# A change to a kernel

A Trainium2 kernel in Tile. Each change is traced through the code before it is run; then its result is given, and at the end why.

## The inputs

From the reference program:

~~~python
D_MODEL = 1024
BATCH = 1
SEQ = 512
DEPTH = 1
HQ_A = 8
HKV_A = 2
DH_A = 64
WINDOW = 128
BLOCK_A = 128
H_B = 4
DK_B = 128
DV_B = 256
GK_RANK = 16
GATE_NORMALIZER = 16.0
CHUNK_B = 64
SUB_B = 16
D_FF = 2816
CONV_W = 3
EPS = 1e-6
QA_W = HQ_A * DH_A
KVA_W = HKV_A * DH_A
QKB_W = H_B * DK_B
VB_W = H_B * DV_B
SPLITS = (QA_W, KVA_W, KVA_W, QKB_W, QKB_W, VB_W, VB_W, GK_RANK, D_MODEL, D_MODEL)
IN_W = QA_W + 2 * KVA_W + 2 * QKB_W + 2 * VB_W + GK_RANK + 2 * D_MODEL
kernel_name = "hybrid_swa_sink_gla_convffn"
_drawn_inputs = setup_inputs
def setup_inputs(seed: int = 0) -> dict:
    key = jax.random.key(seed)
    ks = jax.random.split(key, 17)
    nrm = lambda k, shape, scale: jax.random.normal(k, shape, jnp.float32) * scale
    return {
        "x": nrm(ks[0], (BATCH, SEQ, D_MODEL), 1.0),
        "ln_mix_g": 1.0 + nrm(ks[1], (DEPTH, D_MODEL), 0.05),
        "w_in": nrm(ks[2], (DEPTH, D_MODEL, IN_W), D_MODEL ** -0.5),
        "q_norm_g": 1.0 + nrm(ks[3], (DEPTH, DH_A), 0.05),
        "k_norm_g": 1.0 + nrm(ks[4], (DEPTH, DH_A), 0.05),
        "sinks": nrm(ks[5], (DEPTH, HQ_A), 1.0),
        "w_gk_up": nrm(ks[6], (DEPTH, GK_RANK, QKB_W), GK_RANK ** -0.5),
        "b_gk": nrm(ks[7], (DEPTH, QKB_W), 0.1),
        "gla_norm_g": 1.0 + nrm(ks[8], (DEPTH, DV_B), 0.05),
        "w_branch_a": nrm(ks[9], (DEPTH, QA_W, D_MODEL), QA_W ** -0.5),
        "w_branch_b": nrm(ks[10], (DEPTH, VB_W, D_MODEL), VB_W ** -0.5),
        "w_out": nrm(ks[11], (DEPTH, D_MODEL, D_MODEL), D_MODEL ** -0.5),
        "ln_ffn_g": 1.0 + nrm(ks[12], (DEPTH, D_MODEL), 0.05),
        "w_ffn_in": nrm(ks[13], (DEPTH, D_MODEL, 2 * D_FF), D_MODEL ** -0.5),
        "conv_w": nrm(ks[14], (DEPTH, CONV_W, D_FF), CONV_W ** -0.5),
        "conv_b": nrm(ks[15], (DEPTH, D_FF), 0.02),
        "w_ffn_out": nrm(ks[16], (DEPTH, D_FF, D_MODEL), D_FF ** -0.5),
    }
def setup_inputs(seed=0):
    import zlib
    import numpy as np
    out = dict(_drawn_inputs(seed))
    spreads = {}
    factors = {'q_norm_g': 8.0,
     'k_norm_g': 8.0,
     'sinks': 63.576,
     'b_gk': 3.686,
     'gla_norm_g': 3.405,
     'conv_b': 5.548}
    for name, (base, spread) in spreads.items():
        noise = np.random.default_rng([zlib.crc32(name.encode()), seed]).standard_normal(out[name].shape)
        drawn = base * np.exp(spread * noise) if base else spread * noise
        out[name] = jnp.asarray(drawn.astype(out[name].dtype))
    for name, factor in factors.items():
        out[name] = (out[name] * factor).astype(out[name].dtype)
    return out
~~~

## The kernel

This version passes the check below. Parts that the changes do not touch are left out, as marked.

~~~python
from contextlib import ExitStack, contextmanager
import concourse.bass as bass
import concourse.tile as tile
from concourse import mybir
from concourse.masks import make_identity
from concourse._compat import with_exitstack
F32 = mybir.dt.float32
F32R = mybir.dt.float32r
U32 = mybir.dt.uint32
AF = mybir.ActivationFunctionType
ALU = mybir.AluOpType
AX = mybir.AxisListType.X
P = 128
S = 512
D = 1024
NB = S // P
KT = D // P
HQ, HKV, DH = 8, 2, 64
HB, DK, DV = 4, 128, 256
RANK = 16
FF = 2816
NF = FF // P
EPS = 1e-6
O_QA, O_KA, O_QB, O_KB, O_VB, O_RB, O_GK, O_GA, O_GB = 0, 512, 768, 1280, 1792, 2816, 3840, 3856, 4880
STAGES = (32, 8, 2, 1)
NEG = -1.0e30
@with_exitstack
def hybrid_trunk(ctx: ExitStack, tc: tile.TileContext, x, ln_mix_g, w_in, q_norm_g, k_norm_g, sinks, w_gk_up,
                 b_gk, gla_norm_g, w_branch_a, w_branch_b, w_out, ln_ffn_g, w_ffn_in, conv_w, conv_b, w_ffn_out,
                 out):
    nc = tc.nc
    x, out = x[0], out[0]
    w_in, w_a, w_b, w_o, w_fi, w_fo = (w[0] for w in (w_in, w_branch_a, w_branch_b, w_out, w_ffn_in, w_ffn_out))
    const = ctx.enter_context(tc.tile_pool(name="const", bufs=1))
    wpool = ctx.enter_context(tc.tile_pool(name="wpool", bufs=1))
    apool = ctx.enter_context(tc.tile_pool(name="apool", bufs=1))
    tpool = ctx.enter_context(tc.tile_pool(name="tpool", bufs=1))
    psum = ctx.enter_context(tc.tile_pool(name="psum", bufs=1, space=bass.MemoryType.PSUM))
    uid = [0]
    def nm(s):
        uid[0] += 1
        return f"{s}_{uid[0]}"
    def ctile(shape, name, dt=F32):
        return const.tile(shape, dt, tag=name, name=name)
    def slot(name, dt=F32):
        return apool.tile([P, 2048], dt, tag="slot", name=nm(name), bufs=10)
    def tmp(shape, name, dt=F32):
        n = 1
        for d in shape[1:]:
            n *= d
        tag, size, bufs = ("t0", 16, 12) if n <= 16 else ("t2", 514, 8) if n <= 514 else ("t4", 1040, 3)
        t = tpool.tile([P, size], dt, tag=tag, name=nm(name), bufs=bufs)[0:shape[0], 0:n]
        if len(shape) == 4:
            return t.rearrange("p (a b c) -> p a b c", a=shape[1], b=shape[2])
        return v3(t, shape[1]) if len(shape) == 3 else t
    def bank(name="ps"):
        return psum.tile([P, 512], F32, tag="ps", name=nm(name), bufs=8)
    def v3(ap, a):
        return ap.rearrange("p (a b) -> p a b", a=a)
    def order(ins):
        return tc.keep_in_program_order(ins)
    def matmul(ps, lhsT, rhs, start, stop):
        order(nc.tensor.matmul(ps, lhsT, rhs, start=start, stop=stop))
    tabled = []
    def lookup(out, src, func, **kw):
        ins = nc.scalar.activation(out, src, func, **kw).ins
        if tabled:
            tc.add_manual_dep(ins, tabled[-1], mybir.DependencyInfo(
                mybir.DependencyClass.NoSync, mybir.DependencyReason.DATA), reason="lookup")
        tabled.append(ins.name)
    def transpose(ps, src, idn):
        order(nc.tensor.transpose(ps, src, idn))
    @contextmanager
    def in_order():
        traced = nc.cur_bb.bb.instructions
        first = len(traced)
        yield
        prev = {}
        for ins in traced[first:]:
            if ins.engine in prev:
                tc.add_manual_dep(ins, prev[ins.engine], mybir.DependencyInfo(
                    mybir.DependencyClass.NoSync, mybir.DependencyReason.DATA), reason="in_order")
            prev[ins.engine] = ins.name
    clock, streams, done = [0.0], [], set()
    def step(s):
        try:
            s[0] = clock[0] + next(s[1])
        except StopIteration:
            streams.remove(s)
    def tick(us):
        clock[0] += us
        for s in list(streams):
            if s[0] <= clock[0]:
                step(s)
    def spawn(gen):
        streams.append([clock[0], gen])
        return streams[-1]
    def drain(s):
        while s in streams:
            step(s)
# ... lines 101 to 115 left out
    def fill(n):
        for _ in range(n):
            matmul(warm[:, 0:P], ident, ident, True, True)
# ... lines 119 to 121 left out
    R_CW, R_CB, R_BG, R_GN, R_Q, R_K, NR = 0, 66, 88, 92, 94, 95, 96
    prm = ctile([P, NR], "prm")
    sink = ctile([P, HQ], "sink")
    mask = {}
    def load_params():
        rows = tmp([P, P], "prm_rows")
        nc.sync.dma_start(rows[R_CW:R_CB, :], conv_w[0].rearrange("w (j p) -> (w j) p", p=P))
        nc.sync.dma_start(rows[R_CB:R_BG, :], conv_b[0].rearrange("(j p) -> j p", p=P))
        nc.sync.dma_start(rows[R_BG:R_GN, :], b_gk[0].rearrange("(j p) -> j p", p=P))
        nc.sync.dma_start(rows[R_GN:R_Q, :], gla_norm_g[0].rearrange("(j p) -> j p", p=P))
        for i in range(2):
            nc.sync.dma_start(rows[R_Q:R_K, i * DH:(i + 1) * DH], q_norm_g)
            nc.sync.dma_start(rows[R_K:NR, i * DH:(i + 1) * DH], k_norm_g)
        nc.sync.dma_start(sink, sinks.broadcast_to([P, HQ]))
        return rows
    def params(rows):
        ps = bank()
        transpose(ps[:, 0:NR], rows[0:NR, :], ident[0:NR, 0:NR])
        nc.vector.tensor_copy(prm, ps[:, 0:NR])
        nc.vector.tensor_scalar_mul(prm[:, R_Q:R_K], prm[:, R_Q:R_K], DH ** -0.5)
# ... lines 142 to 154 left out
        for L in STAGES:
# ... lines 156 to 165 left out
        mask.update(low=low, upp=upp, slow=slow)
    units, chunks = [], []
    def unit(loads, shape):
        units.append((loads, shape, []))
        return len(units) - 1
    def chunk(u, sl, shape, mm):
        chunks.append((u, sl, shape, mm))
    loaded = {}
    def load(u):
        if u in loaded or u >= len(units):
            return
        loads, shape, _ = units[u]
        n = shape[0] * shape[1]
        t = wpool.tile([P, 2048], F32, tag="raw", name=nm("raw"), bufs=3)[:, :n]
        t = t.rearrange("p (a b) -> p a b", a=shape[0])
        for dst, src in loads:
            nc.sync.dma_start(t[:, :, dst[0]:dst[1]], src)
        loaded[u] = t
    split, o1 = {}, []
    def do_split(i):
        if i not in split and i < len(chunks):
            run(split_steps(i))
    def split_steps(i):
        u, sl, shape, _ = chunks[i]
        for uu in range(u, u + 3 if i > 1 else 2):
            load(uu)
        n = shape[0] * shape[1]
        src = loaded[u][:, sl[0], sl[1]]
        if i in o1:
            t = slot("wo1", F32R)
            h, l = t[:, 0:n], t[:, D:D + n]
        else:
            h = wpool.tile([P, 1088], F32R, tag="wh", name=nm("wh"), bufs=4)[:, :n]
            l = wpool.tile([P, 1088], F32R, tag="wl", name=nm("wl"), bufs=4)[:, :n]
        split[i] = h, l = [t.rearrange("p (a b) -> p a b", a=shape[0]) for t in (h, l)]
        half = shape[0] // 2 if i < 2 else shape[0]
        for k in range(0, shape[0], half):
            k = slice(k, k + half)
            if i == 0:
                nc.vector.tensor_copy(h[:, k], src[:, k])
            else:
                nc.scalar.copy(h[:, k], src[:, k])
            nc.vector.tensor_sub(l[:, k], src[:, k], h[:, k].bitcast(F32))
            yield
    def mm3(ps, lh, ll, rh, rl, first, last):
        matmul(ps, lh, rh, first, False)
        matmul(ps, lh, rl, False, False)
        matmul(ps, ll, rh, False, last)
    def rstd(ss, n, scale, name, r=None):
        t = tmp([P, n], name + "_v")
        nc.vector.tensor_scalar(t, ss, scale, EPS, ALU.mult, ALU.add)
        r = tmp([P, n], name + "_r") if r is None else r
        nc.gpsimd.tensor_tensor(r, t, neghalf[:, 0:n], ALU.pow)
        return r
    def act_pair(tag):
        h = apool.tile([P, KT, S], F32R, tag=tag + "h", name=nm(tag + "h"), bufs=1)
        l = apool.tile([P, KT, S], F32R, tag=tag + "l", name=nm(tag + "l"), bufs=1)
        return h, l
    def norm(src, gain, out):
        ss = tmp([P, 1], "nss")
        nc.scalar.activation(out, src, AF.Square, accum_out=ss)
        r = rstd(ss, 1, 1.0 / D, "n")
        nc.vector.scalar_tensor_tensor(out, src, r, gain, ALU.mult, ALU.mult)
    def mix_steps(b):
        tok = slice(b * P, (b + 1) * P)
        pss = [bank() for _ in range(2)]
        tiles = [(k, pss[k // 4][:, k % 4 * P:(k % 4 + 1) * P], mix_g[:, k:k + 1]) for k in range(KT)]
        for k, ps, _ in tiles:
            transpose(ps, xt[b][:, k * P:(k + 1) * P], ident)
        yield
        for ks in tiles[:4], tiles[4:]:
# ... lines 237 to 239 left out
            for k, ps, g in ks:
                nc.vector.scalar_tensor_tensor(hT[1][:, k, tok], ps, g, hT[0][:, k, tok].bitcast(F32), ALU.mult,
                                               ALU.subtract)
            yield
    def mix_norm(b):
        ss, sq = tmp([P, 1], "nss"), tmp([P, D], "t4a")
        if b == 2:
            nc.vector.scalar_tensor_tensor(sq, xt[b], 1.0, xt[b], ALU.mult, ALU.mult, accum_out=ss)
        else:
            nc.scalar.activation(sq, xt[b], AF.Square, accum_out=ss)
        rstd(ss, 1, 1.0 / D, "n", r_col[:, b:b + 1])
    def transpose_steps(h, H, L, b):
        pss = [bank() for _ in range(2)]
        dst = [(slice(None), slice(4 * half, 4 * half + 4), slice(b * P, (b + 1) * P)) for half in range(2)]
        for half, ps in enumerate(pss):
            for i in range(4):
                k = 4 * half + i
                transpose(ps[:, i * P:(i + 1) * P], h[:, k * P:(k + 1) * P], ident)
        yield
        for d, ps in zip(dst, pss):
            nc.scalar.copy(H[d], v3(ps, 4))
            yield
        for d, ps in zip(dst, pss):
            nc.vector.tensor_sub(L[d], v3(ps, 4), H[d].bitcast(F32))
            yield
    def run(steps):
        for _ in steps:
            pass
    hT = act_pair("act")
    st = {}
    def tok_major(act, key, ncols, kts, first, last, evac):
        def mm(i):
            H, L = act()
            if first:
                st[key] = [bank() for _ in range(NB)]
            wh, wl = split[i]
            for j, k in enumerate(kts):
                for b in range(NB):
                    sl = (slice(None), k, slice(b * P, (b + 1) * P))
                    f, l_ = first and j == 0, last and j == len(kts) - 1
                    ps = st[key][b][:, 0:ncols]
                    mm3(ps, H[sl], L[sl], wh[:, j, :], wl[:, j, :], f, l_)
                    if l_:
                        evac(b, ps)
                    tick(3 * ncols / 2400)
            if last:
                done.add(key)
        return mm
    def col_major(act, kt, evac, ncol=1, toks=None):
        def mm(i):
            H, L = act()
            wh, wl = split[i]
            for c in range(ncol):
                ps = bank()
                for t0, t1 in toks or ((0, S),):
                    for k in range(kt):
                        w = slice(c * P, (c + 1) * P)
                        mm3(ps[:, t0:t1], wh[:, k, w], wl[:, k, w], H[:, k, t0:t1], L[:, k, t0:t1], k == 0,
                            k == kt - 1)
                        if k == kt - 1 and t1 == S:
                            evac(c, ps)
                        tick(3 * (t1 - t0) / 2400)
        return mm
    def win(c0, c1, k0=0, k1=KT, w=w_in):
        return w.rearrange("(k p) c -> p k c", p=P)[:, k0:k1, c0:c1]
    act_h = lambda: hT
    zk = slot("zk")[:, 0:NB * 272].rearrange("p (a b) -> p a b", a=NB)
    for u2 in range(2):
        u = unit([((0, 256), win(O_KA, O_QB, 4 * u2, 4 * u2 + 4)),
                  ((256, 272), win(O_GK, O_GA, 4 * u2, 4 * u2 + 4))], (4, 272))
        chunk(u, (slice(0, 4), slice(0, 272)), (4, 272), None)
    def kvg(b, half, parts=(0, 1, 2)):
        if (half, parts[0]) == (0, 0):
            st["kvg", b] = bank()[:, 0:272]
        for part in parts:
            act, w = hT[part == 2], split[half][part == 1]
            for k in range(4):
                matmul(st["kvg", b], act[:, 4 * half + k, b * P:(b + 1) * P], w[:, k, :], half + part + k == 0,
                       half + part + k == 6)
    def kvg_out(b):
        nc.scalar.mul(zk[:, b, :], st["kvg", b], r_col[:, b:b + 1])
    def tok_group(act, key, w, c0, evac):
        for u2 in range(2):
            u = unit([((0, 512), win(c0, c0 + 512, 4 * u2, 4 * u2 + 4, w))], (4, 512))
            for c in range(2):
                k0 = 4 * u2 + 2 * c
                chunk(u, (slice(2 * c, 2 * c + 2), slice(0, 512)), (2, 512),
                      tok_major(act, key, 512, (k0, k0 + 1), k0 == 0, k0 == 6, evac))
    def col_group(act, w, c0, ntile, evac):
        for j in range(0, ntile, 2):
            u = unit([((0, 256), win(c0 + j * P, c0 + (j + 2) * P, 0, KT, w))], (KT, 256))
            for c in range(2):
                chunk(u, (slice(0, KT), slice(c * P, (c + 1) * P)), (KT, P),
                      col_major(act, KT, lambda _, ps, j=j + c: evac(j, ps)))
    zqs = []
    def zq(b):
        if not zqs:
            zqs.append(v3(slot("zq"), NB))
        return zqs[0][:, b, :]
    tok_group(act_h, "qa", w_in, O_QA, lambda b, ps: nc.scalar.mul(zq(b), ps, r_col[:, b:b + 1]))
    qk = []
    def qk_evac(which):
        def f(j, ps):
            if not qk:
                qk.extend(v3(slot("qk"), 2 * HB) for _ in range(2))
            for pair in range(2):
                o, t = qk[pair][:, HB * which + j, :], slice(256 * pair, 256 * pair + 256)
                if which == 0:
                    nc.vector.scalar_tensor_tensor(o, ps[:, t], DK ** -0.5, r_row[:, t], ALU.mult, ALU.mult)
                else:
                    nc.vector.tensor_tensor(o, ps[:, t], r_row[:, t], ALU.mult)
        return f
# ... lines 352 to 354 left out
    def vb(b):
        if not vb_s:
            vb_s.extend((slot("vb01"), slot("vb23")))
        return v3(vb_s[b // 2], 2)[:, b % 2, :]
    for half in range(2):
# ... lines 360 to 362 left out
    def gate(which, j):
        key = (which, j // 4)
        if key not in gates:
            gates[key] = v3(slot(f"gate{which}"), 4)
        return gates[key][:, j % 4, :]
    def gate_evac(which):
        def f(j, ps):
            g = gate(which, j)
            nc.vector.tensor_tensor(g, ps, r_row, ALU.mult)
            if which == "a":
                lookup(g, g, AF.Sigmoid)
        return f
    col_group(act_h, w_in, O_GA, KT, gate_evac("a"))
    yaT, ybT, mT, h2T = [], [], [], []
    n_a = len(chunks)
    for j in range(0, KT, 4):
        u = unit([((0, 512), win(j * P, (j + 4) * P, 0, 4, w_a))], (4, 512))
        for c in range(2):
            def evac_a(c2, ps, j=j + 2 * c):
                g = gate("a", j + c2)
                nc.vector.tensor_tensor(g, ps, g, ALU.mult)
            chunk(u, (slice(0, 4), slice(c * 256, (c + 1) * 256)), (4, 256), col_major(lambda: yaT, 4, evac_a, 2))
    col_group(act_h, w_in, O_GB, KT, gate_evac("b"))
    n_rb0 = len(chunks)
    def rb_evac(half):
        def f(b, ps):
            y = vb(b)[:, half * 512:(half + 1) * 512]
            s = tmp([P, 512], "t2a")
            r = r_col[:, b:b + 1]
            lookup(s, ps, AF.Sigmoid, scale=r)
            nc.vector.scalar_tensor_tensor(s, ps, r, s, ALU.mult, ALU.mult)
            nc.vector.tensor_tensor(y, y, s, ALU.mult)
        return f
    for half in range(2):
        tok_group(act_h, f"rb{half}", w_in, O_RB + 512 * half, rb_evac(half))
    n_rb = len(chunks)
    class Halves:
        def __init__(self, pair):
            self.pair = pair
        def __getitem__(self, sl):
            p, k, t = sl
            return self.pair[k // 4][p, k % 4, t]
    def evac_b(j, ps):
        if not mT:
            for n in ("mh", "ml"):
                mT.append([v3(slot(n, F32R), 4) for _ in range(2)])
        H, L = (m[j // 4][:, j % 4, :] for m in mT)
        g = gate("b", j)
        nc.vector.tensor_tensor(g, ps, g, ALU.mult)
        nc.vector.tensor_tensor(g, g, gate("a", j), ALU.add)
        nc.scalar.copy(H, g)
        nc.vector.tensor_sub(L, g, H.bitcast(F32))
    def branch_first(i):
        if i < n_rb + 3:
            return
        pss = [bank() for _ in range(4)]
        for half in range(2):
            if half:
                drain(busy["yb"])
            H, L = ybT[half]
            for c, ps in enumerate(pss):
                wh, wl = split[n_rb + c]
                for k in range(4):
                    kk = 4 * half + k
                    mm3(ps, wh[:, kk, :], wl[:, kk, :], H[:, k, :], L[:, k, :], kk == 0, kk == KT - 1)
                    tick(3 * S / 2400)
                if half:
                    evac_b(c, ps)
    act_y = lambda: (Halves([ybT[0][0], ybT[1][0]]), Halves([ybT[0][1], ybT[1][1]]))
    for j in range(0, KT, 2):
        u = unit([((0, 256), win(j * P, (j + 2) * P, 0, KT, w_b))], (KT, 256))
        for c in range(2):
            chunk(u, (slice(0, KT), slice(c * P, (c + 1) * P)), (KT, P), branch_first if j < 4 else
                  col_major(act_y, KT, lambda _, ps, j=j + c: evac_b(j, ps)))
    x1s = []
    def x1(b):
        return v3(x1s[b // 2], 2)[:, b % 2, :]
    act_m = lambda: (Halves(mT[0]), Halves(mT[1]))
    def out_evac(b, ps):
        y = x1(b)[:, 0:512]
        nc.vector.tensor_tensor(y, ps, y, ALU.add)
    tok_group(act_m, "o0", w_o, 0, out_evac)
    n_o0 = len(chunks)
    for u2 in range(2):
        u = unit([((0, 512), win(512, 1024, 4 * u2, 4 * u2 + 4, w_o))], (4, 512))
        for c in range(2):
            o1.append(len(chunks))
            def mm_o1(i, end=len(o1) == 4):
                if not end:
                    return
                H, L = act_m()
                for b in range(NB):
                    ps = bank()
                    for k in range(KT):
                        wh, wl = (t[:, k % 2, :] for t in split[o1[k // 2]])
                        sl = (slice(None), k, slice(b * P, (b + 1) * P))
                        mm3(ps, H[sl], L[sl], wh, wl, k == 0, k == KT - 1)
                        if b and k == 5:
                            run(transpose_steps(h, h2T[0], h2T[1], b - 1))
                    y = x1(b)[:, 512:1024]
                    nc.vector.tensor_tensor(y, ps, y, ALU.add)
                    h = tmp([P, D], "h2")
                    norm(x1(b), st["g2"], h)
                    do_split(i + 1 + b)
                st["h2"] = h
            chunk(u, (slice(2 * c, 2 * c + 2), slice(0, 512)), (2, 512), mm_o1)
    n_o = len(chunks)
    gT_s = []
    def gT(j):
        while len(gT_s) <= j // 4:
            gT_s.append(v3(slot("gT"), 4))
        return gT_s[j // 4][:, j % 4, :]
    conv = {}
    def evac_fa(j, ps):
        a = tmp([P, S + 2], "conva")
        nc.gpsimd.memset(a[:, 0:2], 0.0)
        nc.scalar.copy(a[:, 2:S + 2], ps)
        t = tmp([P, S], "t2a")
        col = lambda w: prm[:, R_CW + w * NF + j:R_CW + w * NF + j + 1]
        nc.scalar.activation(t, ps, AF.Identity, bias=prm[:, R_CB + j:R_CB + j + 1], scale=col(2))
        nc.vector.scalar_tensor_tensor(t, a[:, 1:S + 1], col(1), t, ALU.mult, ALU.add)
        nc.vector.scalar_tensor_tensor(t, a[:, 0:S], col(0), t, ALU.mult, ALU.add)
        lookup(t, t, AF.Silu)
        conv[j] = t
    def evac_fu(j, ps):
        nc.vector.tensor_tensor(gT(j), conv.pop(j), ps, ALU.mult)
    act_h2 = lambda: h2T
    def ffn_first(i):
        if i < n_o + 3:
            return
        pss = [bank() for _ in range(4)]
        for t0, t1 in ((0, 256), (256, S)):
            for c, ps in enumerate(pss):
                wh, wl = split[n_o + c]
                for k in range(KT):
                    mm3(ps[:, t0:t1], wh[:, k, :], wl[:, k, :], h2T[0][:, k, t0:t1], h2T[1][:, k, t0:t1], k == 0,
                        k == KT - 1)
                    if t0 == 0 and c == 2 and k == 0:
                        run(transpose_steps(st["h2"], h2T[0], h2T[1], NB - 1))
                if t0:
                    (evac_fa, evac_fu)[c % 2](c // 2, ps)
    for j in range(0, NF, 2):
        us = [unit([((0, 256), win(o + j * P, o + (j + 2) * P, 0, KT, w_fi))], (KT, 256)) for o in (0, FF)]
        for c in range(2):
            for u, ev in zip(us, (evac_fa, evac_fu)):
                chunk(u, (slice(0, KT), slice(c * P, (c + 1) * P)), (KT, P),
                      ffn_first if j == 0 else
                      col_major(act_h2, KT, lambda _, ps, j=j + c, ev=ev: ev(j, ps)))
    n_fi = len(chunks)
    fo_act = []
    def fo_split(j):
        if j < 2:
            H, L = tmp([P, S], "gh", F32R), tmp([P, S], "gl", F32R)
        else:
            if j == 2:
                fo_act.extend(act_pair("act"))
            H, L = (t[:, j % KT, :] for t in fo_act)
        nc.scalar.copy(H, gT(j))
        nc.vector.tensor_sub(L, gT(j), H.bitcast(F32))
        return H, L
    TAIL = 4
    fo = {}
    def fo_mm(i, j, b, half, wh, wl, H, L):
        ps = st["fo"][b][half]
        t, w = slice(b * P, (b + 1) * P), slice(half * 512, (half + 1) * 512)
        matmul(ps, H[:, t], wh[:, 0, w], start=j == 0, stop=False)
        matmul(ps, H[:, t], wl[:, 0, w], start=False, stop=False)
        matmul(ps, L[:, t], wh[:, 0, w], start=False, stop=j == NF - 1)
    def fo_chunk(j):
        def mm(i):
            if j == 0:
                st["fo"] = [[bank() for _ in range(2)] for _ in range(NB)]
            fo[j] = (i, j) + (split[i], fo_split(j))
            if j < NF - TAIL:
                for b in range(NB):
                    for half in range(2):
                        fo_mm(i, j, b, half, *split[i], *fo[j][3])
            elif j == NF - 1:
                for b in range(NB):
                    for half in range(2):
                        for jj in range(NF - TAIL, NF):
                            ii, _, (wh, wl), (H, L) = fo[jj]
                            fo_mm(ii, jj, b, half, wh, wl, H, L)
                        w = slice(half * 512, (half + 1) * 512)
                        o = tmp([P, 512], "t2a")
                        nc.vector.tensor_tensor(o, st["fo"][b][half], x1(b)[:, w], ALU.add)
                        nc.sync.dma_start(out[b * P:(b + 1) * P, w], o)
        return mm
    for j in range(0, NF, 2):
        u = unit([((0, D), w_fo.rearrange("(k p) c -> p k c", p=P)[:, j:j + 2, :])], (2, D))
        for c in range(2):
            chunk(u, (slice(c, c + 1), slice(0, D)), (1, D), fo_chunk(j + c))
    gla = {}
    def gla_gates():
        yield 1
        params(gla.pop("rows"))
        rb = tmp([P, NB, P], "rb")
        nc.vector.tensor_copy(rb, r_col.unsqueeze(2).broadcast_to([P, NB, P]))
        ps = bank()
# ... lines 562 to 575 left out
        ps = bank()
# ... lines 577 to 591 left out
        lookup(Bc, Bc, AF.Exp, scale=-1.0)
        lookup(Bc, Bc, AF.Ln, bias=1.0)
# ... lines 594 to 598 left out
    def gla_stream():
# ... lines 600 to 602 left out
        def parts(n):
            t2 = slice(n % 2 * P, (n % 2 + 1) * P)
            return gla["B"][:, :, n * P:(n + 1) * P], qk[n // 2][:, 0:HB, t2], qk[n // 2][:, HB:2 * HB, t2]
        def stage(n, L):
# ... lines 607 to 610 left out
            Q = [tmp([P, 2, 192], "stQ") for _ in range(2)]
            if L > 1:
                K = tmp([P, HB, P], "stK")
# ... lines 614 to 617 left out
            else:
                K = kn
# ... lines 620 to 639 left out
        def prefetch(i):
            if i < len(seq):
                ahead[i] = stage(*seq[i])
        prefetch(0)
        yield 8
        for n in range(NB):
            Bn, qn, kn = parts(n)
            Bl = Bn[:, :, P - 1:P]
            A = As[n % 2]
# ... lines 649 to 707 left out
            if n < NB - 1:
                for h2 in range(2):
# ... lines 710 to 712 left out
                    for h in range(2 * h2, 2 * h2 + 2):
# ... lines 714 to 716 left out
                        else:
                            nc.vector.scalar_tensor_tensor(Sst[:, h, :], Sst[:, h, :], dec[:, h:h + 1], o,
                                                           ALU.mult, ALU.add)
            r = rstd(ss, HB, 1.0 / DV, "y")
            for h in range(HB):
                nc.vector.tensor_scalar_mul(v[:, h, :], pso[h], r[:, h:h + 1])
            yield 1
        done.add("gla")
    def yb_transpose(half):
        if half:
            ybT.append([t[:, 0:4, :] for t in act_pair("act")])
        else:
            ybT.append([v3(slot(s, F32R), 4) for s in ("ybh", "ybl")])
        H, L = ybT[half]
        for n in range(NB):
            ps = bank()
            for k in range(4):
                transpose(ps[:, k * P:(k + 1) * P], vb(n)[:, (4 * half + k) * P:(4 * half + k + 1) * P], ident)
            for e in range(2):
                dst = (slice(None), slice(e, 4, 2), slice(n * P, (n + 1) * P))
                src = v3(ps, 4)[:, e:4:2, :]
                g = prm[:, R_GN + e:R_GN + e + 1]
                nc.scalar.mul(H[dst], src, g)
                nc.vector.scalar_tensor_tensor(L[dst], src, g, H[dst].bitcast(F32), ALU.mult, ALU.subtract)
            yield 1.2
# ... lines 742 to 754 left out
    def attn_stream():
# ... lines 756 to 838 left out
        yaT.extend(v3(slot(s, F32R), 4) for s in ("yah", "yal"))
        H, L = yaT
# ... lines 841 to 846 left out
    def gate_sigmoids():
        for key in (("b", 0), ("b", 1)):
            for j in range(4):
                g = gates[key][:, j, :]
                lookup(g, g, AF.Sigmoid)
                yield 2
# ... lines 853 to 859 left out
    def go(*steps):
        for g in steps:
            next(g)
    with in_order():
        ps = bank()
# ... lines 865 to 895 left out
    for i in range(len(chunks)):
# ... lines 897 to 903 left out
        if i == n_o0 - 4:
            x1s.extend((slot("x1a"), slot("x1b")))
            for b in range(NB):
                nc.sync.dma_start(x1(b), x[b * P:(b + 1) * P, :])
            st["g2"] = tmp([P, D], "g2")
            nc.sync.dma_start(st["g2"], ln_ffn_g.broadcast_to([P, D]))
        if i == n_o0:
            h2T.extend(act_pair("act"))
        if i == n_a:
            drain(busy["attn"])
            if "gla" not in busy:
                busy["gla"] = spawn(gla_stream())
        if i == n_rb0 + 3:
            drain(busy["gla"])
            spawn(gate_sigmoids())
        if i == n_rb - 4:
            busy["yb"] = spawn(yb_transpose(0))
        if i == n_rb:
# ... lines 922 to 930 left out
_INS = ["x", "ln_mix_g", "w_in", "q_norm_g", "k_norm_g", "sinks", "w_gk_up", "b_gk", "gla_norm_g", "w_branch_a",
        "w_branch_b", "w_out", "ln_ffn_g", "w_ffn_in", "conv_w", "conv_b", "w_ffn_out"]
_OUTS = [((1, 512, 1024), "float32")]
def kernel(**inputs):
# ... lines 935 to 941 left out
    for name in _INS:
        a = _np.ascontiguousarray(inputs[name])
        arrays[f"in_{name}_dram"] = a
        args.append(nc.dram_tensor(f"in_{name}_dram", a.shape, _mybir.dt.from_np(a.dtype), kind="ExternalInput").ap())
    for i, (shape, dtype) in enumerate(_OUTS):
        dt = _mybir.dt.from_np(_np.dtype(dtype))
        args.append(nc.dram_tensor(f"out_{i}_dram", shape, dt, kind="ExternalOutput").ap())
# ... lines 949 to 953 left out
~~~

## The check

Each version is built for the chip and then run in the instruction-level simulator with its race detector on. The run must end, and the outputs must be finite and agree with the reference within bounds. A version can fail by a data race, a semaphore race, a deadlock, NaN or inf, wrong values, a read of memory that it has not written, or a refusal by the build. The simulator fills memory that was never written with NaN and refuses most reads of bytes that still belong to an earlier tile. Tile gives a tile its slot at its first write; tiles of one tag take their slots in the order in which the code first writes them, while other ready work may be reordered; a deadlock over slots is found when the kernel is built.

## Change 1, to the kernel above

~~~diff
--- before.py
+++ after.py
@@ -24,6 +24,7 @@
 O_QA, O_KA, O_QB, O_KB, O_VB, O_RB, O_GK, O_GA, O_GB = 0, 512, 768, 1280, 1792, 2816, 3840, 3856, 4880
 STAGES = (32, 8, 2, 1)
 NEG = -1.0e30
+ALL = slice(None)
 @with_exitstack
 def hybrid_trunk(ctx: ExitStack, tc: tile.TileContext, x, ln_mix_g, w_in, q_norm_g, k_norm_g, sinks, w_gk_up,
                  b_gk, gla_norm_g, w_branch_a, w_branch_b, w_out, ln_ffn_g, w_ffn_in, conv_w, conv_b, w_ffn_out,
@@ -35,6 +36,8 @@
     wpool = ctx.enter_context(tc.tile_pool(name="wpool", bufs=1))
     apool = ctx.enter_context(tc.tile_pool(name="apool", bufs=1))
     tpool = ctx.enter_context(tc.tile_pool(name="tpool", bufs=1))
+    dram = ctx.enter_context(tc.tile_pool(name="dram", bufs=1, space=bass.MemoryType.DRAM))
+    spill = dram.tile([S, D], F32, tag="spill", name="spill")
     psum = ctx.enter_context(tc.tile_pool(name="psum", bufs=1, space=bass.MemoryType.PSUM))
     uid = [0]
     def nm(s):
@@ -43,12 +46,12 @@
     def ctile(shape, name, dt=F32):
         return const.tile(shape, dt, tag=name, name=name)
     def slot(name, dt=F32):
-        return apool.tile([P, 2048], dt, tag="slot", name=nm(name), bufs=10)
+        return apool.tile([P, 2048], dt, tag="slot", name=nm(name), bufs=14)
     def tmp(shape, name, dt=F32):
         n = 1
         for d in shape[1:]:
             n *= d
-        tag, size, bufs = ("t0", 16, 12) if n <= 16 else ("t2", 514, 8) if n <= 514 else ("t4", 1040, 3)
+        tag, size, bufs = ("t0", 16, 12) if n <= 16 else ("t2", 514, 7) if n <= 514 else ("t4", 1040, 3)
         t = tpool.tile([P, size], dt, tag=tag, name=nm(name), bufs=bufs)[0:shape[0], 0:n]
         if len(shape) == 4:
             return t.rearrange("p (a b c) -> p a b c", a=shape[1], b=shape[2])
@@ -176,10 +179,10 @@
             return
         loads, shape, _ = units[u]
         n = shape[0] * shape[1]
-        t = wpool.tile([P, 2048], F32, tag="raw", name=nm("raw"), bufs=3)[:, :n]
-        t = t.rearrange("p (a b) -> p a b", a=shape[0])
+        t = wpool.tile([P, 2048], F32, tag="raw", name=nm("raw"), bufs=4)[:, :n]
+        t = v3(t, shape[0])
         for dst, src in loads:
-            nc.sync.dma_start(t[:, :, dst[0]:dst[1]], src)
+            nc.sync.dma_start(t[:, dst[0], dst[1]], src)
         loaded[u] = t
     split, o1 = {}, []
     def do_split(i):
@@ -187,16 +190,17 @@
             run(split_steps(i))
     def split_steps(i):
         u, sl, shape, _ = chunks[i]
+        if callable(sl):
+            sl(False)
         for uu in range(u, u + 3 if i > 1 else 2):
             load(uu)
         n = shape[0] * shape[1]
-        src = loaded[u][:, sl[0], sl[1]]
+        src = sl(True) if callable(sl) else loaded[u][:, sl[0], sl[1]]
         if i in o1:
             t = slot("wo1", F32R)
             h, l = t[:, 0:n], t[:, D:D + n]
         else:
-            h = wpool.tile([P, 1088], F32R, tag="wh", name=nm("wh"), bufs=4)[:, :n]
-            l = wpool.tile([P, 1088], F32R, tag="wl", name=nm("wl"), bufs=4)[:, :n]
+            h, l = (wpool.tile([P, 1088], F32R, tag="w", name=nm(t), bufs=7)[:, :n] for t in ("wh", "wl"))
         split[i] = h, l = [t.rearrange("p (a b) -> p a b", a=shape[0]) for t in (h, l)]
         half = shape[0] // 2 if i < 2 else shape[0]
         for k in range(0, shape[0], half):
@@ -217,10 +221,14 @@
         r = tmp([P, n], name + "_r") if r is None else r
         nc.gpsimd.tensor_tensor(r, t, neghalf[:, 0:n], ALU.pow)
         return r
+    class Halves:
+        def __init__(self, pair):
+            self.pair = pair
+        def __getitem__(self, sl):
+            p, k, t = sl
+            return self.pair[k // 4][p, k % 4, t]
     def act_pair(tag):
-        h = apool.tile([P, KT, S], F32R, tag=tag + "h", name=nm(tag + "h"), bufs=1)
-        l = apool.tile([P, KT, S], F32R, tag=tag + "l", name=nm(tag + "l"), bufs=1)
-        return h, l
+        return [Halves([v3(slot(tag + part, F32R), 4) for _ in range(2)]) for part in "hl"]
     def norm(src, gain, out):
         ss = tmp([P, 1], "nss")
         nc.scalar.activation(out, src, AF.Square, accum_out=ss)
@@ -248,20 +256,44 @@
         else:
             nc.scalar.activation(sq, xt[b], AF.Square, accum_out=ss)
         rstd(ss, 1, 1.0 / D, "n", r_col[:, b:b + 1])
-    def transpose_steps(h, H, L, b):
+    AOP = ("a11", "a12", "a22", "s1", "s2", "s3", "s4")
+    aop, araw = {}, []
+    def aop_tiles(names):
+        for n in names:
+            t = slot(n, F32R)
+            aop[n] = [v3(t[:, 1024 * i:1024 * (i + 1)], 4) for i in range(2)]
+    def part(n, src, c):
+        h, l = (t[:, :, c] for t in aop[n])
+        nc.scalar.copy(h, src)
+        nc.vector.tensor_sub(l, src, h.bitcast(F32))
+    def transpose_steps(h, b):
+        if b % 2 == 0:
+            t = slot(f"araw{b // 2}")
+            araw.append([v3(t[:, 1024 * i:1024 * (i + 1)], 4) for i in range(2)])
+        c = slice(b % 2 * P, (b % 2 + 1) * P)
         pss = [bank() for _ in range(2)]
-        dst = [(slice(None), slice(4 * half, 4 * half + 4), slice(b * P, (b + 1) * P)) for half in range(2)]
         for half, ps in enumerate(pss):
             for i in range(4):
                 k = 4 * half + i
                 transpose(ps[:, i * P:(i + 1) * P], h[:, k * P:(k + 1) * P], ident)
         yield
-        for d, ps in zip(dst, pss):
-            nc.scalar.copy(H[d], v3(ps, 4))
-            yield
-        for d, ps in zip(dst, pss):
-            nc.vector.tensor_sub(L[d], v3(ps, 4), H[d].bitcast(F32))
-            yield
+        for half, ps in enumerate(pss):
+            if b < 2:
+                part(AOP[half], v3(ps, 4), c)
+            nc.scalar.copy(araw[b // 2][half][:, :, c], v3(ps, 4))
+    def sums(b):
+        c = slice(b % 2 * P, (b % 2 + 1) * P)
+        (a11, a12), (a21, a22) = ([t[:, :, c] for t in q] for q in araw)
+        s3, s1, s2, s4 = (tmp([P, 4, P], n) for n in ("s3", "s1", "s2", "s4"))
+        nc.vector.tensor_sub(s3, a21, a11)
+        part("s3", s3, c)
+        nc.vector.tensor_sub(s1, a21, a22)
+        part("s1", s1, c)
+        nc.vector.tensor_sub(s2, a11, s1)
+        part("s2", s2, c)
+        nc.gpsimd.tensor_sub(s4, a12, s2)
+        part("a22", a22, c)
+        part("s4", s4, c)
     def run(steps):
         for _ in steps:
             pass
@@ -305,8 +337,8 @@
     act_h = lambda: hT
     zk = slot("zk")[:, 0:NB * 272].rearrange("p (a b) -> p a b", a=NB)
     for u2 in range(2):
-        u = unit([((0, 256), win(O_KA, O_QB, 4 * u2, 4 * u2 + 4)),
-                  ((256, 272), win(O_GK, O_GA, 4 * u2, 4 * u2 + 4))], (4, 272))
+        u = unit([((ALL, slice(0, 256)), win(O_KA, O_QB, 4 * u2, 4 * u2 + 4)),
+                  ((ALL, slice(256, 272)), win(O_GK, O_GA, 4 * u2, 4 * u2 + 4))], (4, 272))
         chunk(u, (slice(0, 4), slice(0, 272)), (4, 272), None)
     def kvg(b, half, parts=(0, 1, 2)):
         if (half, parts[0]) == (0, 0):
@@ -320,14 +352,14 @@
         nc.scalar.mul(zk[:, b, :], st["kvg", b], r_col[:, b:b + 1])
     def tok_group(act, key, w, c0, evac):
         for u2 in range(2):
-            u = unit([((0, 512), win(c0, c0 + 512, 4 * u2, 4 * u2 + 4, w))], (4, 512))
+            u = unit([((ALL, ALL), win(c0, c0 + 512, 4 * u2, 4 * u2 + 4, w))], (4, 512))
             for c in range(2):
                 k0 = 4 * u2 + 2 * c
                 chunk(u, (slice(2 * c, 2 * c + 2), slice(0, 512)), (2, 512),
                       tok_major(act, key, 512, (k0, k0 + 1), k0 == 0, k0 == 6, evac))
     def col_group(act, w, c0, ntile, evac):
         for j in range(0, ntile, 2):
-            u = unit([((0, 256), win(c0 + j * P, c0 + (j + 2) * P, 0, KT, w))], (KT, 256))
+            u = unit([((ALL, ALL), win(c0 + j * P, c0 + (j + 2) * P, 0, KT, w))], (KT, 256))
             for c in range(2):
                 chunk(u, (slice(0, KT), slice(c * P, (c + 1) * P)), (KT, P),
                       col_major(act, KT, lambda _, ps, j=j + c: evac(j, ps)))
@@ -373,10 +405,10 @@
                 lookup(g, g, AF.Sigmoid)
         return f
     col_group(act_h, w_in, O_GA, KT, gate_evac("a"))
-    yaT, ybT, mT, h2T = [], [], [], []
+    yaT, ybT, mT = [], [], []
     n_a = len(chunks)
     for j in range(0, KT, 4):
-        u = unit([((0, 512), win(j * P, (j + 4) * P, 0, 4, w_a))], (4, 512))
+        u = unit([((ALL, ALL), win(j * P, (j + 4) * P, 0, 4, w_a))], (4, 512))
         for c in range(2):
             def evac_a(c2, ps, j=j + 2 * c):
                 g = gate("a", j + c2)
@@ -396,12 +428,6 @@
     for half in range(2):
         tok_group(act_h, f"rb{half}", w_in, O_RB + 512 * half, rb_evac(half))
     n_rb = len(chunks)
-    class Halves:
-        def __init__(self, pair):
-            self.pair = pair
-        def __getitem__(self, sl):
-            p, k, t = sl
-            return self.pair[k // 4][p, k % 4, t]
     def evac_b(j, ps):
         if not mT:
             for n in ("mh", "ml"):
@@ -430,7 +456,7 @@
                     evac_b(c, ps)
     act_y = lambda: (Halves([ybT[0][0], ybT[1][0]]), Halves([ybT[0][1], ybT[1][1]]))
     for j in range(0, KT, 2):
-        u = unit([((0, 256), win(j * P, (j + 2) * P, 0, KT, w_b))], (KT, 256))
+        u = unit([((ALL, ALL), win(j * P, (j + 2) * P, 0, KT, w_b))], (KT, 256))
         for c in range(2):
             chunk(u, (slice(0, KT), slice(c * P, (c + 1) * P)), (KT, P), branch_first if j < 4 else
                   col_major(act_y, KT, lambda _, ps, j=j + c: evac_b(j, ps)))
@@ -444,7 +470,7 @@
     tok_group(act_m, "o0", w_o, 0, out_evac)
     n_o0 = len(chunks)
     for u2 in range(2):
-        u = unit([((0, 512), win(512, 1024, 4 * u2, 4 * u2 + 4, w_o))], (4, 512))
+        u = unit([((ALL, ALL), win(512, 1024, 4 * u2, 4 * u2 + 4, w_o))], (4, 512))
         for c in range(2):
             o1.append(len(chunks))
             def mm_o1(i, end=len(o1) == 4):
@@ -458,11 +484,12 @@
                         sl = (slice(None), k, slice(b * P, (b + 1) * P))
                         mm3(ps, H[sl], L[sl], wh, wl, k == 0, k == KT - 1)
                         if b and k == 5:
-                            run(transpose_steps(h, h2T[0], h2T[1], b - 1))
+                            run(transpose_steps(h, b - 1))
                     y = x1(b)[:, 512:1024]
                     nc.vector.tensor_tensor(y, ps, y, ALU.add)
                     h = tmp([P, D], "h2")
                     norm(x1(b), st["g2"], h)
+                    nc.sync.dma_start(spill[b * P:(b + 1) * P, :], x1(b))
                     do_split(i + 1 + b)
                 st["h2"] = h
             chunk(u, (slice(2 * c, 2 * c + 2), slice(0, 512)), (2, 512), mm_o1)
@@ -472,42 +499,102 @@
         while len(gT_s) <= j // 4:
             gT_s.append(v3(slot("gT"), 4))
         return gT_s[j // 4][:, j % 4, :]
-    conv = {}
-    def evac_fa(j, ps):
-        a = tmp([P, S + 2], "conva")
-        nc.gpsimd.memset(a[:, 0:2], 0.0)
-        nc.scalar.copy(a[:, 2:S + 2], ps)
-        t = tmp([P, S], "t2a")
-        col = lambda w: prm[:, R_CW + w * NF + j:R_CW + w * NF + j + 1]
-        nc.scalar.activation(t, ps, AF.Identity, bias=prm[:, R_CB + j:R_CB + j + 1], scale=col(2))
-        nc.vector.scalar_tensor_tensor(t, a[:, 1:S + 1], col(1), t, ALU.mult, ALU.add)
-        nc.vector.scalar_tensor_tensor(t, a[:, 0:S], col(0), t, ALU.mult, ALU.add)
-        lookup(t, t, AF.Silu)
-        conv[j] = t
-    def evac_fu(j, ps):
-        nc.vector.tensor_tensor(gT(j), conv.pop(j), ps, ALU.mult)
-    act_h2 = lambda: h2T
-    def ffn_first(i):
-        if i < n_o + 3:
-            return
-        pss = [bank() for _ in range(4)]
-        for t0, t1 in ((0, 256), (256, S)):
-            for c, ps in enumerate(pss):
-                wh, wl = split[n_o + c]
-                for k in range(KT):
-                    mm3(ps[:, t0:t1], wh[:, k, :], wl[:, k, :], h2T[0][:, k, t0:t1], h2T[1][:, k, t0:t1], k == 0,
-                        k == KT - 1)
-                    if t0 == 0 and c == 2 and k == 0:
-                        run(transpose_steps(st["h2"], h2T[0], h2T[1], NB - 1))
-                if t0:
-                    (evac_fa, evac_fu)[c % 2](c // 2, ps)
-    for j in range(0, NF, 2):
-        us = [unit([((0, 256), win(o + j * P, o + (j + 2) * P, 0, KT, w_fi))], (KT, 256)) for o in (0, FF)]
-        for c in range(2):
-            for u, ev in zip(us, (evac_fa, evac_fu)):
-                chunk(u, (slice(0, KT), slice(c * P, (c + 1) * P)), (KT, P),
-                      ffn_first if j == 0 else
-                      col_major(act_h2, KT, lambda _, ps, j=j + c, ev=ev: ev(j, ps)))
+    def ffn_group(j):
+        rows = w_fi.rearrange("(k p) c -> p k c", p=P)
+        ca, cu = (slice(o + j * P, o + (j + 2) * P) for o in (0, FF))
+        lo, hi = slice(0, 4), slice(4, 8)
+        u1 = unit([((lo, ALL), rows[:, lo, ca]), ((hi, ALL), rows[:, lo, cu])], (KT, 256))
+        u2 = unit([((lo, ALL), rows[:, hi, cu]), ((hi, ALL), rows[:, hi, ca])], (KT, 256))
+        B = {}
+        q = lambda u, h: loaded[u][:, h, :]
+        add = nc.gpsimd.tensor_add
+        def src(p):
+            def f(ready):
+                if not B:
+                    load(u1)
+                    load(u2)
+                    B.update(b11=q(u1, lo), b12=q(u1, hi), b22=q(u2, lo), b21=q(u2, hi))
+                    B["t1"] = tmp([P, 4, 256], "t1")
+                    add(B["t1"], B["b11"], B["b12"])
+                    add(B["b12"], B["b12"], B["b22"])
+                if ready:
+                    return B[p]
+                if p == "t2":
+                    add(B["b11"], B["t1"], B["b22"])
+                elif p == "t4":
+                    add(B["b11"], B["b11"], B["b21"])
+            return f
+        B_OF = {"a11": "b11", "s3": "t3", "s1": "t1", "s2": "t2", "a12": "b21", "a22": "t4", "s4": "b22"}
+        place = {"t3": "b12", "t2": "b11", "t4": "b11"}
+        G = {}
+        def mm_of(a):
+            def mm(i):
+                if a in ("a12", "s4"):
+                    ps, new = G["a11" if a == "a12" else "s1"], False
+                else:
+                    ps, new = bank(), True
+                    G[a] = ps
+                (H, L), (wh, wl) = aop[a], split[i]
+                for c in range(2):
+                    o, w = ps[:, 256 * c:256 * (c + 1)], slice(c * P, (c + 1) * P)
+                    for k in range(4):
+                        mm3(o, wh[:, k, w], wl[:, k, w], H[:, k, :], L[:, k, :], new and c + k == 0, k == 3)
+                evac(a)
+            return mm
+        def evac(a):
+            two = lambda t: v3(t, 2)
+            gj = gT2(j)
+            if a == "a11":
+                G["v"] = tmp([P, S], "v")
+                nc.scalar.copy(G["v"], G[a])
+                G["a"] = tmp([P, 2, S + 2], "conva")
+                nc.gpsimd.memset(G["a"][:, :, 0:2], 0.0)
+            elif a == "s2":
+                nc.vector.tensor_sub(G["v"], G["s2"], G["v"])
+                G["w"] = tmp([P, S], "w")
+                nc.vector.tensor_add(G["w"], G["s3"], G["v"])
+                nc.vector.tensor_add(gj[:, :, 256:S], two(G["s1"]), two(G["w"]))
+            elif a == "a12":
+                nc.scalar.copy(G["a"][:, :, 2:258], two(G["a11"]))
+            elif a == "a22":
+                A = G["a"]
+                nc.vector.tensor_sub(A[:, :, 258:S + 2], two(G["a22"]), two(G["w"]))
+                G["t"] = []
+                for c in range(2):
+                    t = tmp([P, S], "t2a")
+                    col = lambda w: prm[:, R_CW + w * NF + j + c:R_CW + w * NF + j + c + 1]
+                    nc.scalar.activation(t, A[:, c, 2:S + 2], AF.Identity,
+                                         bias=prm[:, R_CB + j + c:R_CB + j + c + 1], scale=col(2))
+                    nc.vector.scalar_tensor_tensor(t, A[:, c, 1:S + 1], col(1), t, ALU.mult, ALU.add)
+                    nc.vector.scalar_tensor_tensor(t, A[:, c, 0:S], col(0), t, ALU.mult, ALU.add)
+                    lookup(t, t, AF.Silu)
+                    G["t"].append(t)
+            elif a == "s4":
+                nc.vector.tensor_add(gj[:, :, 0:256], two(G["s1"]), two(G["v"]))
+                for c, t in enumerate(G["t"]):
+                    nc.gpsimd.tensor_mul(gj[:, c, :], gj[:, c, :], t)
+        def add_chunk(a):
+            p = B_OF[a]
+            f = src(p)
+            g = lambda ready: B[place.get(p, p)] if ready else f(False)
+            chunk(u2, g, (4, 256), mm_of(a))
+        return add_chunk
+    def gT2(j):
+        gT(j)
+        return gT_s[j // 4][:, j % 4:j % 4 + 2, :]
+    SEQ = ("a11", "s3", "s1", "s2", "a12", "a22", "s4")
+    first = [ffn_group(j) for j in (0, 2)]
+    for a in ("a11", "a12"):
+        for f in first:
+            f(a)
+    for f in first:
+        for a in SEQ:
+            if a not in ("a11", "a12"):
+                f(a)
+    for j in range(4, NF, 2):
+        f = ffn_group(j)
+        for a in SEQ:
+            f(a)
     n_fi = len(chunks)
     fo_act = []
     def fo_split(j):
@@ -549,7 +636,7 @@
                         nc.sync.dma_start(out[b * P:(b + 1) * P, w], o)
         return mm
     for j in range(0, NF, 2):
-        u = unit([((0, D), w_fo.rearrange("(k p) c -> p k c", p=P)[:, j:j + 2, :])], (2, D))
+        u = unit([((ALL, ALL), w_fo.rearrange("(k p) c -> p k c", p=P)[:, j:j + 2, :])], (2, D))
         for c in range(2):
             chunk(u, (slice(c, c + 1), slice(0, D)), (1, D), fo_chunk(j + c))
     gla = {}
@@ -723,10 +810,7 @@
             yield 1
         done.add("gla")
     def yb_transpose(half):
-        if half:
-            ybT.append([t[:, 0:4, :] for t in act_pair("act")])
-        else:
-            ybT.append([v3(slot(s, F32R), 4) for s in ("ybh", "ybl")])
+        ybT.append([v3(slot(s, F32R), 4) for s in ("ybh", "ybl")])
         H, L = ybT[half]
         for n in range(NB):
             ps = bank()
@@ -908,7 +992,17 @@
             st["g2"] = tmp([P, D], "g2")
             nc.sync.dma_start(st["g2"], ln_ffn_g.broadcast_to([P, D]))
         if i == n_o0:
-            h2T.extend(act_pair("act"))
+            aop_tiles(AOP[:2])
+        if i == n_o:
+            aop_tiles(AOP[2:])
+            sums(2)
+        if i == n_o + 2:
+            run(transpose_steps(st["h2"], NB - 1))
+            sums(3)
+        if i == n_fi + 2:
+            x1s[:] = [slot("x1c"), slot("x1d")]
+            for b in range(NB):
+                nc.sync.dma_start(x1(b), spill[b * P:(b + 1) * P, :])
         if i == n_a:
             drain(busy["attn"])
             if "gla" not in busy:
~~~

### Trace

1. The diff, hunk by hunk.
 - `ALL` is a new constant. A DRAM pool gains `spill` [512,1024].
 - Tag `slot` goes from 10 to 14 buffers, `t2` from 8 to 7, `raw` from 3 to 4.
 - Tags `wh` (4) and `wl` (4) become one tag `w` with 7. `load` takes index pairs, and `split_steps` accepts a callable source.
 - `Halves` moves up. `act_pair` now takes four `slot` tiles instead of two 16 KiB tiles.
 - `transpose_steps`, `part`, `sums` and `aop_tiles` build seven FFN operands.
 - The `unit` calls get the new index form.
 - `mm_o1` stores x1 to `spill`. FFN-in becomes a seven-product scheme with operands `t1` to `t4`, using PSUM tag `ps`.
 - `yb_transpose(1)` takes `slot` tiles. The main loop gains calls at `n_o0`, `n_o`, `n_o+2` and `n_fi+2`.

2. Space. Per partition, `slot` grows by 4×8192 = 32768 bytes, and the `acth`/`actl` tags drop 2×16384 = 32768. `raw` adds 8192, `t2` drops 2080, and `w` drops from 8×4352 to 7×4352, which is 4352. The net growth is 1760 bytes. The full total cannot be formed from the printed lines, and the growth is small.

3. Is the algebra right? A is [tokens, k] and B is [k, columns], with b11/b12 the low-k a/u columns and b21/b22 the high-k ones.
 - `v` = s2·t2 − a11·b11, and `w` = s3·t3 + v expands to −a21b11 + a22(b11+b12+b22).
 - s1·t1 + w = a21b12 + a22b22, the second token half of u.
 - a22·t4 − w = a21b11 + a22b21, the second half of a.
 - s1·t1 + s4·b22 + v = a11b12 + a12b22, the first half of u.
 - a11b11 + a12b21 is the first half of a.
 All four quadrants close.

4. Do the in-place B sums destroy a value early? `b12` becomes t3 at once, and no product uses plain b12. `b11` becomes t2 only when `s2` is split, after `a11` in both chunk orders. It becomes t4 at `a22`, after `s2`. `b21` and `b22` stay intact. This closes with `B_OF` and `place`.

5. PSUM flags. `new and c + k == 0` starts only the first matmul of a bank. By the Trainium skill's PSUM page that clears the whole bank's bits, so columns 256 to 511 are overwritten on their first write without the flag, and `a12` and `s4` then accumulate where bits are set. `G["v"]` copies the a11 bank before `a12` adds to it, and `evac("s2")` reads the s1 bank before `s4`. Tile orders those reads and writes. At most a few of the 8 banks are live.

6. Operand writers. `transpose_steps` writes a11/a12 for b = 0, 1 inside `mm_o1` at b = 1, 2. `sums(2)` at `n_o` follows the b = 2 transpose, and `sums(3)` at `n_o + 2` follows `transpose_steps(st["h2"], 3)`. The first s3 product is chunk `n_o + 4`, so every half is written before its read. GpSimd's new operands (`s4`, the B adds, the gate multiply) are all in SBUF, which it may access.

7. Does `slot` with 14 hold? During `mm_o1`: mT 4, wo1 4, x1 2, a11/a12 2, araw 2, a total of 14. After that mT and wo1 die and five operand slots follow. Later, 7 operands plus 6 gT tiles make 13 once araw is released. In the tail, gT 6, the act pair 4 and x1c/x1d 2 make 12. At branch b, vb 2, ybT 4, gates 4 and mT 4 make 14. These fit.

8. Does `w` with 7 hold wherever several splits are alive together? The unchanged function `branch_first` returns while `i < n_rb + 3`, then runs
 `for half in range(2):` … `for c, ps in enumerate(pss): wh, wl = split[n_rb + c]`.
 Four chunks, `j < 4` with two per unit, share it. Each split takes one h and one l of shape 8×128 = 1024 columns from tag `w`; none is in `o1`, so none goes to a `slot`. That is 8 tiles.

9. Run it by hand. First writes go h0, l0, h1, l1, h2, l2, h3, l3. Once every earlier `w` tile is released, h0 to h3 and l0 to l2 take all seven slots. l3 needs an eighth, or a release.
 - The earliest release among them is h0 or l0, whose last reader is half 1, c = 0, with kk = 4 to 7.
 - The third matmul of half 0, c = 3, k = 0 is `matmul(ps, ll, rh, False, last)` and reads l3.
 - Every matmul goes through `order(...)`, that is `tc.keep_in_program_order`, so half 1 comes after half 0.

10. Could the order be relaxed so that half 1, c = 0 runs first? No: `keep_in_program_order` keeps half 1, c = 0 behind all of half 0 in the code. So l3's `tensor_sub` waits for a slot held by h0/l0, whose release waits for matmuls that stand behind the one waiting for l3. That is a cycle on every schedule. The old tags held 4 + 4 = 8, exactly these tiles. The left-out loop lines decide only how early a split is made, not how many must coexist.

11. Tag `t4` (3 buffers) in `mm_o1` is a second place to count. `g2` lives until `norm(x1(3), ...)`. The split of chunk `n_o`, made in the main loop before the last `mm_o1` runs, first-writes `B["t1"]` of group 0 ([P,4,256] is 1024 elements, so `t4`). The split of chunk `n_o + 1`, also made before it, first-writes `t1` of group 2. At b = 0, h(0) then needs a slot while g2, t1 of group 0 and t1 of group 2 are all live.
 - g2 is released only after the b = 3 norm, whose h(3) comes behind h(0) in the tag.
 - t1 of group 0 is released only after the `s1` split and the `t2` add at chunks `n_o + 5` and `n_o + 6`. Their `w` tiles wait for product matmuls that come behind the h(0) transpose on the PE.
 This is another cycle, reached after the one in step 10.

12. Remaining places. The `spill` stores and reloads go through a Tile DRAM tile, so their write-then-read order is tracked; `x1s[:]` is replaced before the last FFN-out chunk reads x1. `conva` is [P, 2·514] = 1028 columns, which fits in 1040. `mix_steps`, partly left out, indexes `hT` with an integer k in its printed lines, which `Halves` accepts.

13. Weighing. The arithmetic and writers close. Two slot cycles stand: 8 live tiles against `bufs=7` in `w`, met first at `branch_first`, then 4 against 3 in `t4`. Both hold on every schedule and would be found when the build assigns slots. The remaining doubt is the unprintable space total, with growth of 1760 bytes. The forecast is a deadlock at the build.

Verdict before the run: it deadlocks (chance of passing: 3 in 100).

### Result

The version deadlocked.

~~~text
DeadlockException: Deadlock detected!
Tile raw_511_3305 (needed by I-3306, InstDMACopy from kernel.py::185) is waiting for a slot of tag 'raw' of pool 'wpool' (bufs=4); all of that tag's slots are held by raw_463_2947, raw_478_3051, raw_487_3127, raw_492_3137.
Tile wl_491_3134 (needed by I-3136, InstTensorTensor from kernel.py::212) is waiting for a slot of tag 'w' of pool 'wpool' (bufs=7); all of that tag's slots are held by wh_479_3053, wh_481_3083, wh_488_3129, wh_490_3133, wl_480_3054, wl_482_3084, wl_489_3130.
If the tiles on a line above must be live at the same time, raise bufs= for their tag or give some of them another tag.
  line 1043, in kernel: with _tile.TileContext(nc) as tc:
~~~

## Why change 1 failed

Another version passed the same check. Against the failing version (the hunks that bear on the fault; 4 others are left out):

~~~diff
--- before.py
+++ after.py
@@ -200,7 +200,7 @@
             t = slot("wo1", F32R)
             h, l = t[:, 0:n], t[:, D:D + n]
         else:
-            h, l = (wpool.tile([P, 1088], F32R, tag="w", name=nm(t), bufs=7)[:, :n] for t in ("wh", "wl"))
+            h, l = (wpool.tile([P, 1088], F32R, tag=t, name=nm(t), bufs=n_)[:, :n] for t, n_ in (("wh", 4), ("wl", 3)))
         split[i] = h, l = [t.rearrange("p (a b) -> p a b", a=shape[0]) for t in (h, l)]
         half = shape[0] // 2 if i < 2 else shape[0]
         for k in range(0, shape[0], half):
@@ -439,9 +439,9 @@
         nc.scalar.copy(H, g)
         nc.vector.tensor_sub(L, g, H.bitcast(F32))
     def branch_first(i):
-        if i < n_rb + 3:
+        if i < n_rb + 2:
             return
-        pss = [bank() for _ in range(4)]
+        pss = [bank() for _ in range(3)]
         for half in range(2):
             if half:
                 drain(busy["yb"])
@@ -458,7 +458,7 @@
     for j in range(0, KT, 2):
         u = unit([((ALL, ALL), win(j * P, (j + 2) * P, 0, KT, w_b))], (KT, 256))
         for c in range(2):
-            chunk(u, (slice(0, KT), slice(c * P, (c + 1) * P)), (KT, P), branch_first if j < 4 else
+            chunk(u, (slice(0, KT), slice(c * P, (c + 1) * P)), (KT, P), branch_first if j + c < 3 else
                   col_major(act_y, KT, lambda _, ps, j=j + c: evac_b(j, ps)))
     x1s = []
     def x1(b):
@@ -508,22 +508,19 @@
         B = {}
         q = lambda u, h: loaded[u][:, h, :]
         add = nc.gpsimd.tensor_add
-        def src(p):
-            def f(ready):
-                if not B:
-                    load(u1)
-                    load(u2)
-                    B.update(b11=q(u1, lo), b12=q(u1, hi), b22=q(u2, lo), b21=q(u2, hi))
-                    B["t1"] = tmp([P, 4, 256], "t1")
-                    add(B["t1"], B["b11"], B["b12"])
-                    add(B["b12"], B["b12"], B["b22"])
-                if ready:
-                    return B[p]
-                if p == "t2":
-                    add(B["b11"], B["t1"], B["b22"])
-                elif p == "t4":
-                    add(B["b11"], B["b11"], B["b21"])
-            return f
+        def sums_for(p):
+            if not B:
+                load(u1)
+                load(u2)
+                B.update(b11=q(u1, lo), b12=q(u1, hi), b22=q(u2, lo), b21=q(u2, hi))
+            if p == "t3":
+                B["t1"] = tmp([P, 4, 256], "t1")
+                add(B["t1"], B["b11"], B["b12"])
+                add(B["b12"], B["b12"], B["b22"])
+            elif p == "t2":
+                add(B["b11"], B["t1"], B["b22"])
+            elif p == "t4":
+                add(B["b11"], B["b11"], B["b21"])
         B_OF = {"a11": "b11", "s3": "t3", "s1": "t1", "s2": "t2", "a12": "b21", "a22": "t4", "s4": "b22"}
         place = {"t3": "b12", "t2": "b11", "t4": "b11"}
         G = {}
@@ -607,7 +603,7 @@
         nc.scalar.copy(H, gT(j))
         nc.vector.tensor_sub(L, gT(j), H.bitcast(F32))
         return H, L
-    TAIL = 4
+    TAIL = 3
     fo = {}
     def fo_mm(i, j, b, half, wh, wl, H, L):
         ps = st["fo"][b][half]
~~~

`branch_first` returns until its fourth chunk, then walks `split[n_rb + c]` for four chunks in half 0 before it returns to the first in half 1. Each chunk has one h and one l, so 4×2 = 8 tiles of tag `w` must live together, and `bufs=7` offers seven.

The holders are exactly h and l of the first three chunks plus `wh_490`. `wl_491`, the fourth l, waits at its `tensor_sub`. `wh_479` and `wl_480` are last read in half 1, c = 0. `keep_in_program_order` places those matmuls behind half 0, c = 3, whose third matmul reads `wl_491`. That is the cycle.

The `raw` line follows from it. The blocked subtraction likely still reads `raw_463`, so `raw_511` gets no slot, while the other three tiles are later units.

The rule that decides is in the code and the message: all tiles of a tag read before the first can be released need slots. The passing kernel had `wh` and `wl` with 4 each.

The repair shares three chunks (`n_rb + 2`, three banks, `j + c < 3`) with `wh` 4 and `wl` 3. `TAIL = 3` removes the same demand at the end, where four kept splits would also need 8 tiles (not run). This cures the cycle.

On a chip. The build stops while the instructions are being ordered, so no program exists and nothing reaches a chip.

The trace in hindsight. Steps 8 to 10 decided it: eight tiles, seven slots and a fixed matmul order, and the message names h0 to h3 and l0 to l2 as the holders with l3 waiting, as step 9 listed.

Step 11 names a second cycle in `t4`, four live tiles against three; the build stopped earlier, so it is not run. The passing version lacks it, since `sums_for` makes `t1` only at `p == "t3"`.

Step 12 passed over the `TAIL = 4` chunks, which keep four pairs of `w` as well. Step 12 rested on the partly left-out `mix_steps`, and step 2's total could not be formed. The result settles the `w` count only.

To carry over. When two pool tags are merged or shrunk, count every tile that unchanged code keeps live across a group of chunks, such as `branch_first` and the `TAIL` loop, and check whether the first release stands behind a read of the last tile.
